# A change to a kernel

A Trainium2 kernel in Tile. Each change is traced through the code before it is run; then its result is given, and at the end why.

## The inputs

From the reference program:

~~~python
D_MODEL = 1024
BATCH = 1
SEQ = 512
DEPTH = 2
N_MIXERS = 2
N_GLA_LAYERS = (DEPTH + 1) // 2
N_SWA_LAYERS = DEPTH // 2
GLA_HEADS = 4
GLA_DK = D_MODEL // 2
GLA_DV = D_MODEL
GLA_HK = GLA_DK // GLA_HEADS
GLA_HV = GLA_DV // GLA_HEADS
GLA_GATE_RANK = 16
GLA_GATE_NORMALIZER = 16.0
GLA_CHUNK = 64
GLA_IN = 2 * GLA_DK + 2 * GLA_DV + GLA_GATE_RANK
SWA_HEAD_DIM = 64
SWA_Q_HEADS = D_MODEL // SWA_HEAD_DIM
SWA_GROUP = 8
SWA_KV_HEADS = SWA_Q_HEADS // SWA_GROUP
SWA_WINDOW = 128
SWA_BLOCK = SWA_WINDOW
SWA_IN = (SWA_Q_HEADS + 2 * SWA_KV_HEADS) * SWA_HEAD_DIM
D_FF = 4 * D_MODEL
NORM_EPS = 1e-6
DEPTH_2 = 1
CONV_CH = D_MODEL
CONV_WIDTH = 31
N_HEADS = 16
HEAD_DIM = 64
ATTN_DIM = N_HEADS * HEAD_DIM
DILATION_GROUPS = ((128, 1), (512, 4), (2048, 16))
ATTN_BLOCK = 128
D_FF_2 = 2816
FFN_CONV_WIDTH = 3
EPS = 1e-6
SPLITS = (2 * CONV_CH, 2 * CONV_CH + ATTN_DIM, 2 * CONV_CH + 2 * ATTN_DIM, 2 * CONV_CH + 3 * ATTN_DIM)
_drawn_inputs = setup_inputs
def setup_inputs(seed=0):
    out = dict(first_inputs(seed))
    for name, value in second_inputs(seed + 1).items():
        if name != "x":
            out[name + "_2"] = value
    return out
def setup_inputs(seed=0):
    import zlib
    import numpy as np
    out = dict(_drawn_inputs(seed))
    spreads = {}
    factors = {'gla_b_gate_up': 8.0,
     'swa_sinks': 7.848,
     'gate_b_2': 8.0,
     'conv_b_2': 8.0,
     'conv_norm_g_2': 3.541,
     'q_norm_g_2': 8.0,
     'k_norm_g_2': 8.0,
     'ffn_conv_b_2': 7.807}
    for name, (base, spread) in spreads.items():
        noise = np.random.default_rng([zlib.crc32(name.encode()), seed]).standard_normal(out[name].shape)
        drawn = base * np.exp(spread * noise) if base else spread * noise
        out[name] = __import__('jax').numpy.asarray(drawn.astype(out[name].dtype))
    for name, factor in factors.items():
        out[name] = (out[name] * factor).astype(out[name].dtype)
    return out
~~~

## The kernel

This version passes the check below. Parts that the changes do not touch are left out, as marked.

~~~python
# ... lines 1 to 5 stand in the diff
from concourse._compat import with_exitstack
F32 = mybir.dt.float32
F32R = mybir.dt.float32r
AF = mybir.ActivationFunctionType
ALU = mybir.AluOpType
AX = mybir.AxisListType
PSUM = bass.MemoryType.PSUM
P = 128
D = 1024
T = 512
NB = T // P
# ... lines 17 to 19 left out
FULL = (0, T)
HALVES = ((0, T // 2), (T // 2, T))
C_ID, C_UL, C_M, C_SWA, C_SEL, C_DIL, C_LNC = 0, 128, 384, 512, 768, 1024, 1536
# ... lines 23 to 28 left out
    same = (i // 64) == (j // 64)
# ... lines 30 to 45 left out
        self.chunks, self.run, self.ticks = chunks, run, ticks
class Task:
    def __init__(self, gen, rate):
        self.gen, self.rate, self.credit = gen, rate, 0.0
        self.done = False
    def step(self):
        try:
            next(self.gen)
        except StopIteration:
            self.done = True
    def drain(self):
# ... lines 57 to 63 stand in the diff
        def pool(name, bufs, **kw):
            return ctx.enter_context(tc.tile_pool(name=name, bufs=bufs, **kw))
        self.const = pool("const", 1)
        self.sml = pool("sml", 2)
        self.stage = pool("stage", self.N_ST)
        self.work = pool("work", self.N_T)
        self.halo = pool("halo", self.N_H)
# ... lines 71 to 73 left out
        self.items = []
        self.tasks = []
        self.pieces = deque()
        self.stages = deque()
        self.quota = 0.0
# ... lines 79 to 84 stand in the diff
    def t(self, pool, shape, tag, dt=F32, bufs=None):
        kw = {} if bufs is None else {"bufs": bufs}
        return pool.tile(shape, dt, tag=tag, name=self.name(tag), **kw)
    def w(self, dt=F32):
        return self.work.tile([P, T], dt, tag="w", name=self.name("w"))
    def small(self, n, tag):
        return self.t(self.sml, [P, n], tag)
    def pair(self):
        return (self.w(F32R), self.w(F32R))
    def acc(self):
        return self.t(self.mm, [P, T], "acc")
    def ps(self):
        return self.t(self.aux, [P, T], "aux")
# ... lines 98 to 103 stand in the diff
        for i, (w, k0, nk, c0) in enumerate(specs):
            at = 0
            while at < nk:
                kt = min(KU, nk - at)
                it.chunks.append((w, k0 + at * P, c0, kt, at, i))
                at += kt
        self.items.append(it)
        return it
    def plan(self):
        for it in self.items:
# ... lines 114 to 120 left out
    def stage_in(self):
        if not self.stages:
            return
        st = self.stages.popleft()
        w, k0, c0, kt, at, i = st["ch"]
# ... lines 126 to 128 left out
    def piece(self):
        it, st, a, b = self.pieces.popleft()
        w, k0, c0, kt, at, i = st["ch"]
        hi, lo = self.pair()
        n = (b - a) * 256
# ... lines 134 to 140 stand in the diff
        it.left -= 1
        if b == kt:
            self.stage_in()
    def pump(self, w=1.0):
        self.quota += w * self.per_tick
        while self.quota >= 1 and self.pieces and self.pieces[0][0] is self.next:
            self.quota -= 1
            self.piece()
    def task(self, gen, rate=1.0):
        t = Task(gen, rate)
        self.tasks.append(t)
        return t
    def tick(self, w=1.0):
        for t in list(self.tasks):
            t.credit += w * t.rate
            while t.credit >= 1 and not t.done:
                t.credit -= 1
                t.step()
        self.tasks = [t for t in self.tasks if not t.done]
    def go(self):
        for i, it in enumerate(self.items):
# ... lines 162 to 168 left out
    def mmF(self, ps, w, i, s, xs, seg, ks=range(8), first=True, last=True):
        a, b = seg
        todo = []
        c = slice(s * P, s * P + P)
        for k in ks:
# ... lines 174 to 180 stand in the diff
        for k in ks:
# ... lines 182 to 188 stand in the diff
        f = (seg[1] - seg[0]) / T * len(ks) / 8
        self.pump(f)
        evac(n, ps, seg)
        self.tick(f)
    def tileT(self, w, i, xs, b, evac, ks=range(8)):
        ps = self.acc()[:, :256]
        self.mmT(ps, w, i, xs, b, ks)
        f = 0.5 * len(ks) / 8
        self.pump(f)
        evac(b, ps)
        self.tick(f)
    def itemsF(self, w, c0, nt, xs, evac, k0=0, nk=8):
        for n in range(0, nt, 2):
            def run(wt, n=n):
# ... lines 203 to 239 stand in the diff
        self.nc.vector.tensor_scalar(out=v[:, :n], in0=src, scalar1=scale, scalar2=EPS, op0=ALU.mult, op1=ALU.add)
# ... lines 241 to 254 stand in the diff
    nc = B.nc
    const = B.const
    cst = const.tile([P, C_DIL], F32, tag="cst", name="cst")
    nc.sync.dma_start(out=cst[:, :P], in_=I["consts"][:, 0:P])
    B.ident = ident = cst[:, C_ID:C_ID + P]
    B.ones = const.tile([P, 1], F32, tag="ones", name="ones")
    nc.vector.memset(B.ones, 1.0)
    B.mhalf = const.tile([P, 32], F32, tag="mhalf", name="mhalf")
    nc.gpsimd.memset(B.mhalf, -0.5)
    xT = const.tile([P, 8, T], F32, tag="xT", name="xT")
    cols = {}
    def vec_group(items, tag, eng):
        st = B.w()
        at = 0
        for key, ap in items:
# ... lines 270 to 273 left out
        ps = B.ps()
# ... lines 275 to 277 left out
        for key, ap in items:
# ... lines 279 to 287 left out
    def params2():
# ... lines 289 to 292 left out
        fw = I["ffn_conv_w_2"][0].rearrange("k (t p) -> (k t) p", p=P)
        vec_group([("fwA", fw[0:88])], "vec5", nc.sync)
        vec_group([("fwB", fw[88:132])], "vec6", nc.sync)
    gcol = lambda name, l: cols[name][:, 8 * l:8 * l + 8]
# ... lines 297 to 330 stand in the diff
        ex, qk, vs, sgs = {}, {}, {}, {}
        def start_block(b):
            blk = slice(b * P, (b + 1) * P)
            ss = B.small(2, "xss")
            for hf in range(2):
                x = S["x"][b][hf]
                pt = B.ps()
                for j in range(4):
                    nc.tensor.transpose(pt[:, j * P:(j + 1) * P], x[:, j * P:(j + 1) * P], ident)
                nc.vector.tensor_copy(xT[:, hf * 4:hf * 4 + 4, blk], pt.rearrange("p (j q) -> p j q", j=4))
                for j in range(hf * 4, hf * 4 + 4):
                    hi, lo = xs[j]
                    split_scaled(hi[:, blk], lo[:, blk], xT[:, j, blk], gcol("mix_pre", 0)[:, j:j + 1])
            for hf in range(2):
                q = B.w()
                nc.scalar.activation(out=q, in_=S["x"][b][hf], func=AF.Square, accum_out=ss[:, hf:hf + 1])
            nc.vector.tensor_tensor(out=ss[:, 0:1], in0=ss[:, 0:1], in1=ss[:, 1:2], op=ALU.add)
            B.rsqrt(st["r"][:, b:b + 1], ss[:, 0:1], 1.0 / D, 1)
        def ev_v(h):
            def f(b, ps):
                if b == 0:
                    vs[h] = [B.w(), B.w()]
                nc.scalar.activation(out=vs[h][b // 2][:, (b % 2) * 256:(b % 2) * 256 + 256], in_=ps, func=AF.Copy, scale=st["r"][:, b:b + 1])
            return f
        def ev_g(h):
            def f(b, ps):
# ... lines 357 to 364 stand in the diff
                nc.gpsimd.tensor_tensor(out=sg, in0=th[:, :256], in1=S["gnb"], op=ALU.mult)
# ... lines 366 to 376 stand in the diff
            setup2()
            B.tileT(wt, 1, xs, NB - 1, ev_g(0))
            st["R"] = B.w()
            B.bc_sbuf(st["R"], st["r"], FULL)
            lw = {}
            hi, lo = S["lw"]
# ... lines 383 to 425 left out
                nc.gpsimd.tensor_tensor(out=x, in0=x, in1=st["R"], op=ALU.mult)
# ... lines 427 to 443 left out
        def core(h):
# ... lines 445 to 507 left out
            for e in range(2):
# ... lines 509 to 511 left out
                hl = B.pair()
                B.split(hl[0], hl[1], pt)
                o.append(hl)
        def setup():
# ... lines 516 to 532 left out
        def setup2():
# ... lines 534 to 536 left out
            hi, lo = [B.w(F32R), B.w(F32R)], [B.w(F32R), B.w(F32R)]
# ... lines 538 to 558 left out
        kk = ev_k(0)
# ... lines 560 to 568 left out
            k2(n, ps, seg)
            if n == 0:
                launch(2)
# ... lines 572 to 606 stand in the diff
            nb = (seg[1] - seg[0]) // P
            c = B.small(2, "c")
# ... lines 609 to 616 stand in the diff
        us = [[] for _ in range(NCH)]
        def ev_up(ch):
            def f(n, ps, seg):
# ... lines 620 to 622 left out
                hi, lo = us[ch][n]
# ... lines 624 to 634 left out
        def ev_down(n, ps, seg):
            yw = S["yw"][n]
# ... lines 637 to 641 left out
        def down(ch):
            for c in range(0, 8, 4):
                def run(wt, c=c):
                    for n in range(4):
                        B.tileF(wt, n // 2, n % 2, us[ch], c + n, ev_first if ch == 0 else ev_down, ks=range(4))
                B.add([(w_down, ch * 512, 4, c * P), (w_down, ch * 512, 4, c * P + 256)], run, 2)
        def ev_last(n, ps, seg):
# ... lines 649 to 657 stand in the diff
            r2, r4, c = B.small(2, "r2"), B.small(2, "r4"), B.small(2, "c")
            r = st["r"][:, a // P:b // P]
            nc.vector.tensor_tensor(out=r2, in0=r, in1=r, op=ALU.mult)
            nc.vector.tensor_tensor(out=r4, in0=r2, in1=r2, op=ALU.mult)
# ... lines 662 to 670 left out
        uu = []
        r0 = (NCH - 2) * 512
        def run(wt):
            uu.extend(us[NCH - 2] + us[NCH - 1])
            for n in range(4):
# ... lines 676 to 683 stand in the diff
            self.queue, self.mid, self.stop = deque(), [], False
        def gen(self):
            while True:
                for m in self.mid:
                    m[0] += 1
                if self.mid and self.mid[0][0] >= self.l1 + self.l2:
                    self.stages[2](*self.mid.pop(0)[1:])
                for m in self.mid:
                    if m[0] == self.l1:
                        m[2] = self.stages[1](*m[1:])
                if self.queue:
                    q = self.queue.popleft()
                    self.mid.append([0, q, self.stages[0](q)])
                elif not self.mid and self.stop:
                    return
                yield
    def swa(st, o, w, sinks):
        xs = st["xs"]
        S = {}
        po = {}
        def t0(a):
# ... lines 705 to 732 stand in the diff
            for e in range(2):
                for kk in range(2):
# ... lines 735 to 741 stand in the diff
                nc.scalar.activation(out=v2(pt), in_=v2(pq), func=AF.Copy)
            else:
                nc.scalar.activation(out=pt, in_=pq, func=AF.Copy)
            return pt
        def t2(a, pt):
# ... lines 747 to 758 left out
            if b == NB - 1:
                hl = B.pair()
                B.split(hl[0], hl[1], po[j])
                o.append(hl)
        pipe = Pipe((t0, t1, t2), 4, 3)
        def setup():
            S["bq8"] = B.t(B.sml, [P, 8], "bq8", bufs=1)
# ... lines 766 to 779 stand in the diff
            S["v"] = B.w()
# ... lines 781 to 812 stand in the diff
        S = {}
        cv, o, tha, mb, ms, cs = {}, [], {}, {}, [], []
        po = {}
        def setup():
# ... lines 817 to 830 left out
        def t0(a):
            hp, b, q, k, v = a
            n = (b + 1) * P
            if b == 0:
                S["bias"] = []
                for e in range(2):
                    slope = 2.0 ** (-8.0 * (2 * hp + e + 1) / 16)
                    t = B.w()
                    nc.scalar.activation(out=t, in_=S["dil"], func=AF.Copy, scale=-slope)
# ... lines 840 to 849 stand in the diff
                    out=s[e][:, :n], in0=pp[e][:, :n], in1=S["bias"][e][:, T - n:], scale=1.0, scalar=-3.0e38, op0=ALU.add, op1=ALU.max, accum_out=mx[:, e:e + 1])
            nc.vector.tensor_scalar(out=mx, in0=mx, scalar1=-1.0, scalar2=None, op0=ALU.mult)
            for e in range(2):
# ... lines 853 to 859 stand in the diff
            n = (b + 1) * P
            pt = []
            for e in range(2):
                pq = B.ps()
# ... lines 864 to 869 left out
        def t2(a, pt):
# ... lines 871 to 877 left out
            if b == NB - 1:
                hl = B.pair()
                B.split(hl[0], hl[1], po[hp])
                o.append(hl)
        pipe = Pipe((t0, t1, t2), 2, 1)
        def ev_qkv(g, i):
            def f(b, ps):
                if (g, i) not in S:
                    S[g, i] = [B.w(), B.w()]
                dst = S[g, i][b // 2][:, (b % 2) * 256:(b % 2) * 256 + 256]
                nc.scalar.activation(out=dst, in_=ps, func=AF.Copy, scale=st["r"][:, b:b + 1])
                if i:
                    if (g, "ss") not in S:
                        S[g, "ss"] = B.small(32, "qss")
                    q = B.w()
                    nc.scalar.activation(out=q[:, :256], in_=dst, func=AF.Square)
                    c = (i - 1) * 16 + b * 4
                    nc.vector.tensor_reduce(out=S[g, "ss"][:, c:c + 4], in_=q[:, :256].rearrange("p (h d) -> p h d", d=64), axis=AX.X, op=ALU.add)
                if i == 2 and b == NB - 1:
                    B.task(prep(g), 1.0)
            return f
        def prep(g):
# ... lines 900 to 902 left out
            tr = {}
            for i in (1, 2):
                for hf in range(2):
                    t = S[g, i][hf].rearrange("p (c d) -> p c d", d=64)
                    c = (i - 1) * 16 + hf * 8
                    nc.vector.tensor_tensor(out=t, in0=t, in1=rs[:, c:c + 8].unsqueeze(2).to_broadcast([P, 8, 64]), op=ALU.mult)
            yield
            for s in range(2):
                for i in (1, 2):
                    pq = B.ps()
# ... lines 913 to 921 stand in the diff
                S["task"] = B.task(pipe.gen(), 1.0)
        def ev_gate(n, ps, seg):
            th = S["th", n] = B.w()
            nc.vector.tensor_tensor(out=th, in0=ps, in1=st["R"], op=ALU.mult)
            nc.scalar.activation(out=th, in_=th, func=AF.Tanh, scale=0.5)
        def ev_val(n, ps, seg):
            th = S["th", n]
            a = B.t(B.halo, [P, T + 32], "halo")
            nc.vector.memset(a[:, 0:30], 0.0)
            nc.vector.tensor_tensor(out=a[:, 30:30 + T], in0=ps, in1=st["R"], op=ALU.mult)
            nc.vector.scalar_tensor_tensor(out=a[:, 30:30 + T], in0=th, scalar=1.0, in1=a[:, 30:30 + T], op0=ALU.add, op1=ALU.mult)
# ... lines 933 to 944 stand in the diff
                j, a = S["convs"].popleft()
                c = cv[j] = B.w()
                nc.scalar.activation(out=c, in_=a[:, 30:30 + T], func=AF.Identity, scale=cwt[:, 30, j:j + 1], bias=cols["conv_b_2"][:, j:j + 1])
                for k in range(30):
# ... lines 949 to 958 stand in the diff
            Rc = B.w()
            B.bc_sbuf(Rc, r, FULL)
            yield
            for j in range(8):
# ... lines 963 to 966 left out
                hl = B.pair()
# ... lines 968 to 973 left out
            nc.vector.tensor_tensor(out=t, in0=ps, in1=st["R"], op=ALU.mult)
# ... lines 975 to 977 left out
            nc.vector.tensor_tensor(out=t, in0=ps, in1=st["R"], op=ALU.mult)
# ... lines 979 to 981 left out
        def ev_ya(n, ps, seg):
            t = tha[n]
            nc.vector.scalar_tensor_tensor(out=t, in0=t, scalar=1.0, in1=ps, op0=ALU.add, op1=ALU.mult)
            nc.vector.scalar_tensor_tensor(out=t, in0=t, scalar=0.5, in1=mb[n], op0=ALU.mult, op1=ALU.add)
            hl = B.pair()
            B.split(hl[0], hl[1], t)
            ms.append(hl)
# ... lines 989 to 1000 stand in the diff
            B.rsqrt(nst["r"], B.tok_sum(nst["acc"], FULL), 1.0 / D, NB)
            yield
            nst["R"] = B.w()
            B.bc_sbuf(nst["R"], nst["r"], FULL)
        QKV = (4096, 2048, 3072)
# ... lines 1006 to 1013 stand in the diff
            if g:
                for i in range(3):
                    B.itemT(w, QKV[i] + 256 * g, xs, ev_qkv(g, i))
# ... lines 1017 to 1020 left out
        for n in range(0, 8, 2):
            def run(wt, n=n):
                for s in range(2):
                    B.tileF(wt, 0, s, xs, n + s, ev_gb)
                if n == 0:
                    pipe.stop = True
                    S["task"].drain()
                for s in range(2):
                    B.tileF(wt, 1, s, o, n + s, ev_yb)
                if n == 4:
                    S["conv"].drain()
# ... lines 1032 to 1034 left out
        def run_c(wt):
            S["cn"].drain()
# ... lines 1037 to 1042 left out
    def ffn2(st):
        xs = st["xs"]
        wu, wd = I["w_up_2"][0], I["w_down_2"][0]
        S = {}
# ... lines 1047 to 1061 left out
            nc.vector.tensor_tensor(out=y[:, 2:2 + T], in0=ps, in1=st["R"], op=ALU.mult)
# ... lines 1063 to 1072 left out
        def ev_val(n, ps, seg):
# ... lines 1074 to 1079 left out
            hl = B.pair()
# ... lines 1081 to 1086 left out
        def down(i0, n, last):
            for cp in range(2):
                def run(wt, cp=cp):
                    u = [us[i] for i in range(i0, i0 + n)]
                    for c in range(2):
                        def ev(b, ps, c=c):
                            o = xo[b][cp][:, c * 256:(c + 1) * 256]
                            nc.vector.tensor_tensor(out=o, in0=o, in1=ps, op=ALU.add)
                            if last:
                                cc = cp * 512 + c * 256
                                nc.sync.dma_start(out=out[0, b * P:(b + 1) * P, cc:cc + 256], in_=o)
# ... lines 1098 to 1100 left out
        chunks = [(0, 4), (4, 4), (8, 4), (12, 4), (16, 4), (20, 2)]
        for c, (i0, n) in enumerate(chunks):
            up(i0, n)
            if c:
                down(*chunks[c - 1], False)
# ... lines 1106 to 1121 stand in the diff
        params1()
        params2()
# ... lines 1124 to 1130 stand in the diff
    g_setup()
    setup1_at = b_setup1
    S1 = [x for x in B.items if x.chunks[0][2] == 4096 and x.chunks[0][0].tensor is I["w_in_2"].tensor][0]
    r0 = S1.run
# ... lines 1135 to 1165 left out
~~~

## The check

Each version is built for the chip and then run in the instruction-level simulator with its race detector on. The run must end, and the outputs must be finite and agree with the reference within bounds. A version can fail by a data race, a semaphore race, a deadlock, NaN or inf, wrong values, a read of memory that it has not written, or a refusal by the build. The simulator fills memory that was never written with NaN and refuses most reads of bytes that still belong to an earlier tile. Tile gives a tile its slot at its first write; tiles of one tag take their slots in the order in which the code first writes them, while other ready work may be reordered; a deadlock over slots is found when the kernel is built.

## Change 1, to the kernel above

~~~diff
--- before.py
+++ after.py
@@ -1,5 +1,5 @@
 from collections import deque
-from contextlib import ExitStack
+from contextlib import ExitStack, nullcontext
 import concourse.bass as bass
 import concourse.tile as tile
 from concourse import mybir
@@ -57,7 +57,10 @@
         while not self.done:
             self.step()
 class Body:
-    N_T, N_ST, N_H = 73, 4, 4
+    URGENT = 300
+    EARLY = 200
+    PW = ((2, 0), (0, 2))
+    N_T, N_ST, N_H = 72, 4, 5
     def __init__(self, ctx, tc):
         self.tc, self.nc = tc, tc.nc
         self.n = 0
@@ -79,6 +82,9 @@
         self.per_tick = 0.0
         self.lo_pat = [self.nc.vector]
         self.lo_i = 0
+        self.strict = False
+        self.steps = []
+        self.waiting = deque()
     def name(self, s):
         self.n += 1
         return f"{s}_{self.n}"
@@ -98,6 +104,21 @@
     def split(self, hi, lo, src, eng=None):
         self.nc.scalar.activation(out=hi, in_=src, func=AF.Copy)
         (eng or self.nc.vector).tensor_tensor(out=lo, in0=src, in1=hi.bitcast(F32), op=ALU.subtract)
+    def stack(self, h, l):
+        t = self.w(F32R)
+        self.move((t[64:, :], h[64:, :]), (t[:64, :], l[64:, :]), (h[64:, :], l[:64, :]))
+        return h, t
+    def twice(self, h):
+        t = self.w(F32R)
+        self.move((t[:64, :], h[64:, :]), (t[64:, :], h[64:, :]), (h[64:, :], h[:64, :]))
+        return h, t
+    def move(self, *pairs):
+        for o, i in pairs:
+            self.nc.sync.dma_start(out=o.bitcast(F32), in_=i.bitcast(F32))
+    def scores(self, ps, q, e, blk, kh, kl, k0, n):
+        c = slice(blk * P, blk * P + P)
+        self.nc.tensor.matmul(ps, lhsT=q[e][:, c], rhs=kh[e][:, k0:k0 + n], start=True, stop=False)
+        self.nc.tensor.matmul(ps, lhsT=q[e][:, c], rhs=kl[e][:, k0:k0 + n], start=False, stop=True)
     def add(self, specs, run, ticks):
         it = Item([], run, ticks)
         it.w, it.own = {}, False
@@ -134,7 +155,8 @@
         eng = self.lo_pat[self.lo_i % len(self.lo_pat)]
         self.lo_i += 1
         src = st["t"][:, a:b, :].rearrange("p t n -> p (t n)")
-        self.split(hi[:, :n], lo[:, :n], src, eng)
+        with self.tc.high_priority(self.EARLY):
+            self.split(hi[:, :n], lo[:, :n], src, eng)
         for k in range(a, b):
             s = slice((k - a) * 256, (k - a + 1) * 256)
             it.w[at + k, i] = (hi[:, s], lo[:, s])
@@ -174,7 +196,30 @@
             (wh, wl), (xh, xl) = w[k, i], xs[k]
             todo += [(wh[:, c], xh[:, a:b]), (wl[:, c], xh[:, a:b]), (wh[:, c], xl[:, a:b])]
         for n, (l, r) in enumerate(todo):
-            self.nc.tensor.matmul(ps, lhsT=l, rhs=r, start=first and n == 0, stop=last and n == len(todo) - 1)
+            i = self.nc.tensor.matmul(ps, lhsT=l, rhs=r, start=first and n == 0, stop=last and n == len(todo) - 1)
+            if n == 0:
+                self.lead(i)
+            if n == len(todo) // 2 - 1:
+                self.step()
+        self.step()
+    def mmPair(self, h, w, i, xs, seg, ks):
+        a, b = seg
+        todo = []
+        c = [slice(s * P, s * P + P) for s in range(2)]
+        for k in ks:
+            (wh, wl), (xh, xl) = w[k, i], xs[k]
+            for s in range(2):
+                todo += [(s, wh[:, c[s]], xh[:, a:b]), (s, wl[:, c[s]], xh[:, a:b])]
+        for k in ks:
+            (wh, wl), (xh, xl) = w[k, i], xs[k]
+            for s in range(2):
+                todo += [(s, wh[:, c[s]], xl[:, a:b])]
+        for n, (s, l, r) in enumerate(todo):
+            i = self.nc.tensor.matmul(h[s], lhsT=l, rhs=r, start=n == 2 * s, stop=n >= len(todo) - 2)
+            if n == 0:
+                self.lead(i)
+            if n % 12 == 11:
+                self.step()
     def mmT(self, ps, w, i, xs, blk, ks=range(8)):
         todo = []
         s = slice(blk * P, blk * P + P)
@@ -182,7 +227,34 @@
             (wh, wl), (xh, xl) = w[k, i], xs[k]
             todo += [(xh[:, s], wh), (xh[:, s], wl), (xl[:, s], wh)]
         for n, (l, r) in enumerate(todo):
-            self.nc.tensor.matmul(ps, lhsT=l, rhs=r, start=n == 0, stop=n == len(todo) - 1)
+            i = self.nc.tensor.matmul(ps, lhsT=l, rhs=r, start=n == 0, stop=n == len(todo) - 1)
+            if n == 0:
+                self.lead(i)
+            if n == len(todo) // 2 - 1:
+                self.step()
+        self.step()
+    def lead(self, i):
+        if self.strict:
+            self.tc.keep_in_program_order(i)
+    def urgent(self):
+        return self.tc.high_priority(self.URGENT) if self.strict else nullcontext()
+    def when(self, st, seg, f):
+        self.waiting.append((lambda: st is None or seg in st["ready"], f))
+        self.check()
+    def check(self):
+        while self.waiting and self.waiting[0][0]():
+            with self.urgent():
+                self.waiting.popleft()[1]()
+    def flush(self):
+        while self.waiting:
+            self.step()
+    def step(self):
+        for t in list(self.steps):
+            t.step()
+        self.steps = [t for t in self.steps if not t.done]
+        self.check()
+    def soon(self, gen):
+        self.steps.append(Task(gen, 1.0))
     def tileF(self, w, i, s, xs, n, evac, seg=FULL, ks=range(8)):
         ps = self.acc()[:, :seg[1] - seg[0]]
         self.mmF(ps, w, i, s, xs, seg, ks)
@@ -203,37 +275,56 @@
                 for s in range(2):
                     self.tileF(wt, 0, s, xs, n + s, evac, ks=range(nk))
             self.add([(w, k0, nk, c0 + n * P)], run, 2 * nk / 8)
-    def itemHalves(self, specs, xs, evac, after=None, nk=8):
+    def itemHalves(self, specs, xs, evac, after=None, nk=8, opens=False, st=None):
         def run(wt):
             for seg in HALVES:
                 for i in range(len(specs)):
-                    for s in range(2):
-                        self.tileF(wt, i, s, xs, 2 * i + s, evac, seg, range(nk))
+                    if i == 0 and not opens:
+                        h = [self.acc()[:, :256] for _ in range(2)]
+                        self.mmPair(h, wt, i, xs, seg, range(nk))
+                    else:
+                        ps = self.acc()
+                        h = [ps[:, s * 256:s * 256 + 256] for s in range(2)]
+                        for s in range(2):
+                            self.mmF(h[s], wt, i, s, xs, seg, range(nk))
+                    self.pump(nk / 8 * self.PW[not opens][seg != HALVES[0]])
+                    def ev(i=i, h=h, seg=seg):
+                        for s in range(2):
+                            evac(2 * i + s, h[s], seg)
+                    self.when(st, seg, ev)
+                    self.tick(nk / 8)
                 if after is not None:
-                    after(seg)
+                    self.when(st, seg, lambda seg=seg: after(seg))
+                self.strict = True
+            self.flush()
+            self.strict = opens
         self.add(specs, run, 2 * len(specs) * nk / 8)
     def itemT(self, w, c0, xs, evac):
         def run(wt):
             for b in range(NB):
                 self.tileT(wt, 0, xs, b, evac)
         self.add([(w, 0, 8, c0)], run, 2)
-    def sq_add(self, acc, j, src, seg, bias=None):
+    def sq_add(self, acc, key, src, seg, bias=None, eng=None):
         nc = self.nc
         a, b = seg
         kw = {} if bias is None else {"bias": bias}
-        if j == 0 or j == 7:
-            nc.scalar.activation(out=acc[j // 7][:, a:b], in_=src, func=AF.Square, **kw)
+        if key not in acc:
+            acc[key] = [self.w(), set()]
+        t, begun = acc[key]
+        if seg not in begun and FULL not in begun:
+            begun.add(seg)
+            nc.scalar.activation(out=t[:, a:b], in_=src, func=AF.Square, **kw)
         else:
-            s = self.w()
+            s = self.t(self.halo, [P, T + 32], "halo")
             nc.scalar.activation(out=s[:, :b - a], in_=src, func=AF.Square, **kw)
-            nc.gpsimd.tensor_tensor(out=acc[0][:, a:b], in0=acc[0][:, a:b], in1=s[:, :b - a], op=ALU.add)
+            (eng or nc.gpsimd).tensor_tensor(out=t[:, a:b], in0=t[:, a:b], in1=s[:, :b - a], op=ALU.add)
     def tok_sum(self, acc, seg):
         a, b = seg
         ps = self.ps()
         nb = (b - a) // P
         for i in range(nb):
-            for n, t in enumerate(acc):
-                self.nc.tensor.matmul(ps[:, i:i + 1], lhsT=t[:, a + i * P:a + (i + 1) * P], rhs=self.ones, start=n == 0, stop=n == len(acc) - 1)
+            for n, (t, _) in enumerate(acc.values()):
+                self.lead(self.nc.tensor.matmul(ps[:, i:i + 1], lhsT=t[:, a + i * P:a + (i + 1) * P], rhs=self.ones, start=n == 0, stop=n == len(acc) - 1))
         return ps[:, :nb]
     def rsqrt(self, out, src, scale, n):
         v = self.small(32, "rsv")
@@ -241,14 +332,14 @@
         self.nc.gpsimd.tensor_tensor(out=out, in0=v[:, :n], in1=self.mhalf[:, :n], op=ALU.pow)
     def bcast(self, ps, r, nb):
         for i in range(nb):
-            self.nc.tensor.matmul(ps[:, i * P:(i + 1) * P], lhsT=r[:, i:i + 1].to_broadcast([P, P]), rhs=self.ident, start=True, stop=True)
+            self.lead(self.nc.tensor.matmul(ps[:, i * P:(i + 1) * P], lhsT=r[:, i:i + 1].to_broadcast([P, P]), rhs=self.ident, start=True, stop=True))
     def bc_sbuf(self, R, r, seg):
         a, b = seg
         ps = self.ps()
         self.bcast(ps, r[:, a // P:b // P], (b - a) // P)
         self.nc.scalar.activation(out=R[:, a:b], in_=ps[:, :b - a], func=AF.Copy)
     def state(self):
-        return {"xs": [], "c": {}}
+        return {"xs": [], "ready": set()}
 @with_exitstack
 def body(ctx: ExitStack, tc: tile.TileContext, I: dict, out: bass.AP):
     B = Body(ctx, tc)
@@ -297,34 +388,46 @@
     def split_scaled(hi, lo, src, g):
         nc.scalar.activation(out=hi, in_=src, func=AF.Copy, scale=g)
         nc.vector.scalar_tensor_tensor(out=lo, in0=src, scalar=g, in1=hi.bitcast(F32), op0=ALU.mult, op1=ALU.subtract)
+    SL = {HALVES[0]: (0, 1, 9, 2), HALVES[1]: (1, 2, 4, 2)}
     def closing(st, yw, acc, coef, post_g, next_g, seg, want_R):
         a, b = seg
         nb = (b - a) // P
+        for _ in range(SL[seg][0]):
+            yield
         c = coef(B.tok_sum(acc, seg), seg)
-        yield
+        for _ in range(SL[seg][1]):
+            yield
         pc = B.ps()
         B.bcast(pc, c, nb)
         if not st["xs"]:
             st["xs"] += [B.pair() for _ in range(8)]
-            st["acc"] = (B.w(), B.w())
+            st["acc"] = {}
             st["r"] = B.small(NB, "r")
         for j in range(8):
-            d = B.w()
+            d = B.t(B.halo, [P, T + 32], "halo")
             nc.vector.scalar_tensor_tensor(out=d[:, :b - a], in0=yw[j][:, a:b], scalar=post_g()[:, j:j + 1], in1=pc[:, :b - a], op0=ALU.mult, op1=ALU.mult)
             (nc.vector if j % 2 else nc.gpsimd).tensor_tensor(out=xT[:, j, a:b], in0=xT[:, j, a:b], in1=d[:, :b - a], op=ALU.add)
+            nc.scalar.activation(out=st["xs"][j][0][:, a:b], in_=xT[:, j, a:b], func=AF.Copy, scale=next_g()[:, j:j + 1])
         for j in range(8):
             hi, lo = st["xs"][j]
-            split_scaled(hi[:, a:b], lo[:, a:b], xT[:, j, a:b], next_g()[:, j:j + 1])
-        for j in range(8):
-            B.sq_add(st["acc"], j, xT[:, j, a:b], seg)
-        for _ in range(1 if want_R else 8):
-            yield
-        B.rsqrt(st["r"][:, a // P:b // P], B.tok_sum(st["acc"], seg), 1.0 / D, nb)
-        if want_R:
-            yield
-            if "R" not in st:
-                st["R"] = B.w()
-            B.bc_sbuf(st["R"], st["r"], seg)
+            nc.vector.scalar_tensor_tensor(out=lo[:, a:b], in0=xT[:, j, a:b], scalar=next_g()[:, j:j + 1], in1=hi.bitcast(F32)[:, a:b], op0=ALU.mult, op1=ALU.subtract)
+        def norm():
+            for _ in range(SL[seg][2] if want_R else 16):
+                yield
+            for j in range(8):
+                B.sq_add(st["acc"], j % 2 if want_R else 0, xT[:, j, a:b], seg, None, nc.vector if want_R and j % 2 else None)
+            for _ in range(1):
+                yield
+            ts = B.tok_sum(st["acc"], seg)
+            B.rsqrt(st["r"][:, a // P:b // P], ts, 1.0 / D, nb)
+            for _ in range(SL[seg][3]):
+                yield
+            if want_R:
+                if "R" not in st:
+                    st["R"] = B.w()
+                B.bc_sbuf(st["R"], st["r"], seg)
+            st["ready"].add(seg)
+        yield from norm()
     def gla(st, o, w, w_gu, b_gu, g_norm):
         xs = st["xs"]
         S = {}
@@ -357,8 +460,6 @@
                 if b == 0:
                     sgs[h] = [B.w(), B.w()]
                 sg = sgs[h][b // 2][:, (b % 2) * 256:(b % 2) * 256 + 256]
-                if b == 0 and h == 0:
-                    pass
                 th = B.w()
                 nc.scalar.activation(out=th[:, :256], in_=ps, func=AF.Tanh, scale=S["rh"][:, b:b + 1])
                 nc.vector.scalar_tensor_tensor(out=th[:, :256], in0=th[:, :256], scalar=1.0, in1=ps, op0=ALU.add, op1=ALU.mult)
@@ -366,11 +467,11 @@
             return f
         def run0(wt):
             for b in range(NB):
-                start_block(b)
-                nc.vector.tensor_scalar(out=S["rh"][:, b:b + 1], in0=st["r"][:, b:b + 1], scalar1=0.5, scalar2=None, op0=ALU.mult)
                 if b < 2:
                     for _ in range(4):
                         B.piece()
+                start_block(b)
+                nc.vector.tensor_scalar(out=S["rh"][:, b:b + 1], in0=st["r"][:, b:b + 1], scalar1=0.5, scalar2=None, op0=ALU.mult)
                 B.tileT(wt, 0, xs, b, ev_v(0))
                 if b:
                     B.tileT(wt, 1, xs, b - 1, ev_g(0))
@@ -572,35 +673,30 @@
         B.itemsF(w, 768, 2, xs, k23)
         B.itemT(w, 1024 + 768, xs, ev_v(3))
         B.itemT(w, 2048 + 768, xs, with_launch(ev_g(3), 3, 3))
-        return setup, setup2, lambda: [S[h].drain() for h in range(3)], lambda: S[3].drain()
-    def out_proj(w, o, most, rest, n_most, bias, post_g, next_g, st, want_R):
+        return setup, setup2, lambda n: [S[h].drain() for h in range(n // 2)]
+    def out_proj(w, o, need, cuts, bias, post_g, next_g, st, want_R):
         S = {}
         def evac(n, ps, seg):
             a, b = seg
             bb = None if bias is None else bias()[:, n:n + 1]
             if n == 0:
                 S["yw"] = [B.w() for _ in range(8)]
-                S["acc"] = (B.w(), B.w())
+                S["acc"] = {}
             if bias is None:
                 nc.scalar.activation(out=S["yw"][n][:, a:b], in_=ps, func=AF.Copy)
             else:
                 nc.scalar.activation(out=S["yw"][n][:, a:b], in_=ps, func=AF.Identity, bias=bb)
-            B.sq_add(S["acc"], n, ps, seg, bb)
+            B.sq_add(S["acc"], int(n == 7), ps, seg, bb, nc.vector if n == 6 else None)
         def run(wt):
-            most()
-            pss = []
-            for n in range(3):
-                ps = B.acc()
-                B.mmF(ps, wt, n // 2, n % 2, o, FULL, range(n_most), last=False)
-                B.pump(n_most / 8)
-                B.tick(n_most / 8)
-                pss.append(ps)
-            rest()
-            for n in range(3):
-                B.mmF(pss[n], wt, n // 2, n % 2, o, FULL, range(n_most, 8), first=False)
-                B.pump(1 - n_most / 8)
-                evac(n, pss[n], FULL)
-                B.tick(1 - n_most / 8)
+            pss = [B.acc() for _ in range(3)]
+            for a, b in zip((0,) + cuts, cuts + (8,)):
+                need(b)
+                for n in range(3):
+                    B.mmF(pss[n], wt, n // 2, n % 2, o, FULL, range(a, b), first=a == 0, last=b == 8)
+                    B.pump((b - a) / 8)
+                    if b == 8:
+                        evac(n, pss[n], FULL)
+                    B.tick((b - a) / 8)
             B.tileF(wt, 1, 1, o, 3, evac)
         B.add([(w, 0, 8, 0), (w, 0, 8, 256)], run, 4)
         def coef(ps, seg):
@@ -609,8 +705,8 @@
             B.rsqrt(c[:, :nb], ps, 1.0 / D, nb)
             return c
         def after(seg):
-            S["t"] = B.task(closing(st, S["yw"], S["acc"], coef, post_g, next_g, seg, want_R), 2.0)
-        B.itemHalves([(w, 0, 8, 512), (w, 0, 8, 768)], o, lambda n, ps, seg: evac(n + 4, ps, seg), after)
+            B.soon(closing(st, S["yw"], S["acc"], coef, post_g, next_g, seg, want_R))
+        B.itemHalves([(w, 0, 8, 512), (w, 0, 8, 768)], o, lambda n, ps, seg: evac(n + 4, ps, seg), after, opens=True)
     def mlp(st, w_up, w_down, post_g, next_g, nst, want_R):
         S = {}
         NCH = 8
@@ -649,9 +745,9 @@
             a, b = seg
             yw = S["yw"][n][:, a:b]
             if n == 0:
-                S["acc"] = (B.w(), B.w())
+                S["acc"] = {}
             nc.vector.tensor_tensor(out=yw, in0=yw, in1=ps, op=ALU.add)
-            B.sq_add(S["acc"], n, yw, seg)
+            B.sq_add(S["acc"], int(n == 7), yw, seg, None, nc.vector if n == 6 else None)
         def coef(ps, seg):
             a, b = seg
             nb = (b - a) // P
@@ -676,8 +772,8 @@
                 B.tileF(wt, n // 2, n % 2, uu, n, ev_last)
         B.add([(w_down, r0, 8, 0), (w_down, r0, 8, 256)], run, 4)
         def after(seg):
-            B.task(closing(nst, S["yw"], S["acc"], coef, post_g, next_g, seg, want_R), 2.0)
-        B.itemHalves([(w_down, r0, 8, 512), (w_down, r0, 8, 768)], uu, lambda n, ps, seg: ev_last(n + 4, ps, seg), after)
+            B.soon(closing(nst, S["yw"], S["acc"], coef, post_g, next_g, seg, want_R))
+        B.itemHalves([(w_down, r0, 8, 512), (w_down, r0, 8, 768)], uu, lambda n, ps, seg: ev_last(n + 4, ps, seg), after, opens=True)
     class Pipe:
         def __init__(self, stages, l1, l2):
             self.stages, self.l1, self.l2 = stages, l1, l2
@@ -705,28 +801,26 @@
             j, b, q = a
             g = j // 4
             lo = 0 if b else 128
-            s = B.w()
-            mx, sm, es = B.t(B.sml, [P, 2], "amx", bufs=4), B.t(B.sml, [P, 2], "asm", bufs=4), B.t(B.sml, [P, 2], "aes", bufs=4)
-            pp = [B.ps(), B.ps()]
+            s = [B.w(), B.w()]
+            mx, sm = B.t(B.sml, [P, 2], "amx", bufs=4), B.t(B.sml, [P, 2], "asm", bufs=4)
+            pp = B.ps()
             for e in range(2):
-                rows = slice(64 * e, 64 * e + 64)
-                nc.tensor.matmul(pp[e][:, lo:256], lhsT=q[rows, b * P:(b + 1) * P], rhs=S["kd"][g][rows, (b - 1) * P + lo:(b + 1) * P], start=True, stop=True)
+                nc.gpsimd.tensor_copy(s[e][:, 256:257], S["nsk"][:, 2 * j + e:2 * j + e + 1])
+                B.scores(pp[:, e * 256:e * 256 + 256], q, e, b, S["kd"][g], S["kl"][g], max(b - 1, 0) * P, 256)
             for e in range(2):
                 nc.vector.tensor_tensor_reduce(
-                    out=s[:, e * 256 + lo:e * 256 + 256], in0=pp[e][:, lo:256], in1=cst[:, C_SWA + lo:C_SWA + 256],
-                    scale=1.0, scalar=S["snk"][:, 2 * j + e:2 * j + e + 1], op0=ALU.add, op1=ALU.max, accum_out=mx[:, e:e + 1])
-            nc.vector.tensor_tensor(out=es, in0=S["snk"][:, 2 * j:2 * j + 2], in1=mx, op=ALU.subtract)
-            nc.vector.tensor_scalar(out=mx, in0=mx, scalar1=-1.0, scalar2=None, op0=ALU.mult)
+                    out=s[e][:, lo:256], in0=pp[:, e * 256:e * 256 + 256 - lo], in1=cst[:, C_SWA + lo:C_SWA + 256],
+                    scale=-1.0, scalar=S["nsk"][:, 2 * j + e:2 * j + e + 1], op0=ALU.add, op1=ALU.min, accum_out=mx[:, e:e + 1])
             for e in range(2):
-                c = slice(e * 256 + lo, e * 256 + 256)
-                nc.scalar.activation(out=s[:, c], in_=s[:, c], func=AF.Exp, bias=mx[:, e:e + 1], accum_out=sm[:, e:e + 1])
-            nc.scalar.activation(out=es, in_=es, func=AF.Exp)
-            nc.vector.tensor_tensor(out=sm, in0=sm, in1=es, op=ALU.add)
+                nc.scalar.activation(out=s[e][:, lo:257], in_=s[e][:, lo:257], func=AF.Exp, scale=-1.0, bias=mx[:, e:e + 1], accum_out=sm[:, e:e + 1])
             nc.vector.reciprocal(out=sm, in_=sm)
             for e in range(2):
-                c = slice(e * 256 + lo, e * 256 + 256)
-                nc.vector.tensor_scalar(out=s[:, c], in0=s[:, c], scalar1=sm[:, e:e + 1], scalar2=None, op0=ALU.mult)
+                if NRM[e]:
+                    nc.scalar.activation(out=s[e][:, lo:256], in_=s[e][:, lo:256], func=AF.Copy, scale=sm[:, e:e + 1])
+                else:
+                    nc.vector.tensor_scalar(out=s[e][:, lo:256], in0=s[e][:, lo:256], scalar1=sm[:, e:e + 1], scalar2=None, op0=ALU.mult)
             return s
+        NRM = (0, 0)
         def t1(a, s):
             j, b, q = a
             pq = B.ps()
@@ -735,7 +829,7 @@
                     if b == 0 and kk == 0:
                         continue
                     c = slice(e * 256 + kk * P, e * 256 + kk * P + P)
-                    nc.tensor.transpose(pq[:, c], s[:, c], ident)
+                    nc.tensor.transpose(pq[:, c], s[e][:, kk * P:kk * P + P], ident)
             pt = B.w()
             if b == 0:
                 v2 = lambda t: t.rearrange("p (e k q) -> p e k q", e=2, k=2)[:, :, 1, :]
@@ -766,14 +860,17 @@
             nc.vector.tensor_scalar(out=S["bq8"], in0=cols["swa_b_in"][:, 0:8], scalar1=0.125, scalar2=None, op0=ALU.mult)
             S["snk"] = B.t(B.sml, [P, 16], "snk", bufs=1)
             nc.sync.dma_start(out=S["snk"], in_=sinks.partition_broadcast(P))
+            S["nsk"] = B.t(B.sml, [P, 16], "nsk", bufs=1)
+            nc.vector.tensor_scalar(out=S["nsk"], in0=S["snk"], scalar1=-1.0, scalar2=None, op0=ALU.mult)
         def ready():
-            S["kd"] = []
+            S["kd"], S["kl"] = [], []
             for g in range(2):
                 ps = B.ps()
                 nc.tensor.matmul(ps, lhsT=cst[:, C_SEL + g * P:C_SEL + (g + 1) * P], rhs=S["kT"], start=True, stop=True)
-                t = B.w()
-                nc.scalar.activation(out=t, in_=ps, func=AF.Copy)
-                S["kd"].append(t)
+                kh, kl = B.pair()
+                B.split(kh, kl, ps)
+                S["kd"].append((kh, kh))
+                S["kl"].append((kl, kl))
             pv = B.ps()
             for b in range(NB):
                 nc.tensor.transpose(pv[:, b * P:(b + 1) * P], S["vT"][:, b * P:(b + 1) * P], ident)
@@ -781,32 +878,36 @@
             nc.vector.tensor_copy(S["v"], pv)
             for j in range(2):
                 pipe.queue.extend((j, b, S["q", j]) for b in range(NB))
-            S["task"] = B.task(pipe.gen(), 4.0)
+            S["task"] = B.task(pipe.gen(), 3.0)
         def ev(n, ps, seg):
             a, b = seg
             key = ["kT", "vT", ("q", 0), ("q", 1)][n] if n < 4 else ("q", n - 2)
             if key not in S:
-                S[key] = B.w()
-            t = S[key][:, a:b]
-            nc.vector.tensor_tensor(out=t, in0=ps, in1=st["R"][:, a:b], op=ALU.mult)
+                S[key] = B.w() if n < 2 else B.pair()
+            t = S[key][:, a:b] if n < 2 else B.w()[:, :b - a]
             if n < 2:
+                nc.vector.tensor_tensor(out=t, in0=ps, in1=st["R"][:, a:b], op=ALU.mult)
                 nc.scalar.activation(out=t, in_=t, func=AF.Identity, bias=cols["swa_b_in"][:, 8 + n:9 + n])
             else:
-                nc.scalar.activation(out=t, in_=t, func=AF.Identity, scale=0.125, bias=S["bq8"][:, n - 2:n - 1])
+                bq = S["bq8"][:, n - 2:n - 1]
+                h, l = S[key][0][:, a:b], S[key][1][:, a:b]
+                nc.vector.scalar_tensor_tensor(out=t, in0=ps, scalar=0.125, in1=st["R"][:, a:b], op0=ALU.mult, op1=ALU.mult)
+                nc.scalar.activation(out=h, in_=t, func=AF.Identity, bias=bq)
+                nc.vector.scalar_tensor_tensor(out=l, in0=t, scalar=bq, in1=h.bitcast(F32), op0=ALU.add, op1=ALU.subtract)
+                if b == T:
+                    S[key] = B.stack(*S[key])
             if n >= 4:
                 pipe.queue.extend((n - 2, b_, S[key]) for b_ in range(NB))
         def after(seg):
             if seg[1] == T:
                 ready()
-        B.itemHalves([(w, 0, 8, 1024), (w, 0, 8, 0)], xs, ev, after)
+        B.itemHalves([(w, 0, 8, 1024), (w, 0, 8, 0)], xs, ev, after, st=st)
         B.itemsF(w, 256, 6, xs, lambda n, ps, seg: ev(n + 4, ps, seg))
-        def most():
-            while len(o) < 6:
+        def need(n):
+            pipe.stop = n == 8
+            while len(o) < n:
                 S["task"].step()
-        def rest():
-            pipe.stop = True
-            S["task"].drain()
-        return setup, most, rest
+        return setup, need
     def block2(st, nst):
         xs = st["xs"]
         w = I["w_in_2"][0]
@@ -840,10 +941,14 @@
                     nc.gpsimd.tensor_tensor(out=t, in0=t, in1=S["lnc"], op=ALU.add)
                     S["bias"].append(t)
             mx, sm = B.t(B.sml, [P, 2], "amx", bufs=4), B.t(B.sml, [P, 2], "asm", bufs=4)
-            pp = [B.ps(), B.ps()]
+            m = max(n, 256)
+            if b < 2:
+                pp = B.ps()
+                pp = [pp[:, :256], pp[:, 256:]]
+            else:
+                pp = [B.ps(), B.ps()]
             for e in range(2):
-                rows = slice(64 * e, 64 * e + 64)
-                nc.tensor.matmul(pp[e][:, :n], lhsT=q[rows, b * P:(b + 1) * P], rhs=k[rows, :n], start=True, stop=True)
+                B.scores(pp[e][:, :m], q, e, b, k[0], k[1], 0, m)
             s = [B.w(), B.w()]
             for e in range(2):
                 nc.vector.tensor_tensor_reduce(
@@ -853,7 +958,7 @@
                 nc.scalar.activation(out=s[e][:, :n], in_=s[e][:, :n], func=AF.Exp, bias=mx[:, e:e + 1], accum_out=sm[:, e:e + 1])
             nc.vector.reciprocal(out=sm, in_=sm)
             for e in range(2):
-                nc.vector.tensor_scalar(out=s[e][:, :n], in0=s[e][:, :n], scalar1=sm[:, e:e + 1], scalar2=None, op0=ALU.mult)
+                nc.scalar.activation(out=s[e][:, :n], in_=s[e][:, :n], func=AF.Copy, scale=sm[:, e:e + 1])
             return s
         def t1(a, s):
             b = a[1]
@@ -913,9 +1018,9 @@
                     for b in range(NB):
                         c = (b % 2) * 256 + s * P
                         nc.tensor.transpose(pq[:, b * P:(b + 1) * P], S[g, i][b // 2][:, c:c + P], ident)
-                    t = B.w()
-                    nc.scalar.activation(out=t, in_=pq, func=AF.Copy, scale=S["qkg"][:, i - 1:i])
-                    tr[i] = t
+                    hl = B.pair()
+                    split_scaled(hl[0], hl[1], pq, S["qkg"][:, i - 1:i])
+                    tr[i] = B.stack(*hl) if i == 1 else [B.twice(t) for t in hl]
                 pipe.queue.extend((2 * g + s, b, tr[1], tr[2], S[g, 0]) for b in range(NB))
                 yield
             if g == 0:
@@ -933,12 +1038,12 @@
             S["convs"].append((n, a))
             if n == 0:
                 S["conv"] = B.task(conv(), S_CONV)
-        S_CONV = 1.0
+        S_CONV = 1.1
         S["convs"] = deque()
         S["cdone"] = 0
         def conv():
             cwt = S["cwt"]
-            S["cacc"] = (B.w(), B.w())
+            S["cacc"] = {}
             while S["cdone"] < 8:
                 while not S["convs"]:
                     yield
@@ -949,10 +1054,9 @@
                     nc.vector.scalar_tensor_tensor(out=c, in0=a[:, k:k + T], scalar=cwt[:, k, j:j + 1], in1=c, op0=ALU.mult, op1=ALU.add)
                     if k % 5 == 4:
                         yield
-                B.sq_add(S["cacc"], j, c, FULL)
+                B.sq_add(S["cacc"], 0, c, FULL)
                 S["cdone"] += 1
         def conv_norm():
-            r = B.small(NB, "r2")
             r = B.t(B.sml, [P, NB], "cr", bufs=1)
             B.rsqrt(r, B.tok_sum(S["cacc"], FULL), 1.0 / D, NB)
             yield
@@ -989,12 +1093,12 @@
         def ev_out(n, ps, seg):
             if n == 0:
                 nst["xs"] += [B.pair() for _ in range(8)]
-                nst["acc"] = (B.w(), B.w())
+                nst["acc"] = {}
                 nst["r"] = B.small(NB, "r")
             nc.vector.scalar_tensor_tensor(out=xT[:, n, :], in0=ps, scalar=0.5, in1=xT[:, n, :], op0=ALU.mult, op1=ALU.add)
             hi, lo = nst["xs"][n]
             split_scaled(hi, lo, xT[:, n, :], cols["norm2_g_2"][:, n:n + 1])
-            B.sq_add(nst["acc"], n, xT[:, n, :], FULL)
+            B.sq_add(nst["acc"], n // 4, xT[:, n, :], FULL)
             if n == 7:
                 B.task(norm_end(), 2.0)
         def norm_end():
@@ -1006,8 +1110,18 @@
         def run0(wt):
             for b0 in (0, 2):
                 for i in range(2):
+                    ps = B.acc()
                     for b in (b0, b0 + 1):
-                        B.tileT(wt, i, xs, b, ev_qkv(0, i))
+                        B.mmT(ps[:, (b % 2) * 256:(b % 2) * 256 + 256], wt, i, xs, b)
+                        B.pump(0.5)
+                    def ev(i=i, ps=ps, b0=b0):
+                        for b in (b0, b0 + 1):
+                            ev_qkv(0, i)(b, ps[:, (b % 2) * 256:(b % 2) * 256 + 256])
+                    B.when(st, HALVES[b0 // 2], ev)
+                    B.tick(1.0)
+                B.strict = True
+            B.flush()
+            B.strict = False
         B.add([(w, 0, 8, QKV[0]), (w, 0, 8, QKV[1])], run0, 4)
         B.itemT(w, QKV[2], xs, ev_qkv(0, 2))
         for g in range(4):
@@ -1106,16 +1220,15 @@
         down(*chunks[-1], True)
     sts = [B.state() for _ in range(6)]
     o1, o2 = [], []
-    g_setup, g_setup2, most, rest = gla(sts[0], o1, I["gla_w_in"][0], I["gla_w_gate_up"][0], I["gla_b_gate_up"][0], I["gla_g_norm"][0])
+    g_setup, g_setup2, need = gla(sts[0], o1, I["gla_w_in"][0], I["gla_w_gate_up"][0], I["gla_b_gate_up"][0], I["gla_g_norm"][0])
     post = lambda n, l: (lambda: gcol(n, l))
-    out_proj(I["gla_w_out"][0], o1, most, rest, 6, None, post("ln_mix_post", 0), post("ln_mlp_pre", 0), sts[1], False)
+    out_proj(I["gla_w_out"][0], o1, need, (6,), None, post("ln_mix_post", 0), post("ln_mlp_pre", 0), sts[1], False)
     mlp(sts[1], I["mlp_w_up"][0], I["mlp_w_down"][0], post("ln_mlp_post", 0), post("mix_pre", 1), sts[2], True)
-    s_setup, most, rest = swa(sts[2], o2, I["swa_w_in"][0], I["swa_sinks"][0])
-    out_proj(I["swa_w_out"][0], o2, most, rest, 6, lambda: cols["swa_b_out"], post("ln_mix_post", 1), post("ln_mlp_pre", 1), sts[3], False)
+    s_setup, need = swa(sts[2], o2, I["swa_w_in"][0], I["swa_sinks"][0])
+    out_proj(I["swa_w_out"][0], o2, need, (4, 6), lambda: cols["swa_b_out"], post("ln_mix_post", 1), post("ln_mlp_pre", 1), sts[3], False)
     mlp(sts[3], I["mlp_w_up"][1], I["mlp_w_down"][1], post("ln_mlp_post", 1), lambda: cols["norm1_g_2"], sts[4], True)
     b_setup, b_setup1 = block2(sts[4], sts[5])
     ffn2(sts[5])
-    it = {}
     first = B.items[0].run
     def run_first(wt):
         first(wt)
@@ -1124,7 +1237,6 @@
         s_setup()
         b_setup()
     B.items[0].run = run_first
-    k = next(i for i, x in enumerate(B.items) if x.chunks and x.chunks[0][0] is None) if False else None
     B.items[0].own = True
     B.items[0].lo = B.items[1].lo = [nc.gpsimd]
     B.plan()
~~~

### Trace

1. The hunks, in order.
- Import and constants: `nullcontext`; tag `w` goes from 73 to 72 slots, tag `halo` from 4 to 5.
- `strict`, `steps`, `waiting`: trace-time Python state.
- `stack`, `twice`, `move`: SBUF-to-SBUF DMAs between partition halves of F32R tiles, through `bitcast(F32)`. `scores`: two F32R matmuls, K=128.
- `piece`: priority only.
- `mmF`, `mmT`, `mmPair`: `lead` and `step` inside the matmul loops; `mmPair` uses two `acc` tiles.
- `itemHalves`: two 256-column groups share one `acc` bank; evacuation is deferred through `when`.
- `sq_add`, `tok_sum`: `acc` becomes a dict; scratch moves to `halo`.
- `closing`: `d` moves to `halo`; hi and lo are written apart; `ready` is set at the end.
- `gla`, `out_proj`, `mlp`: `piece` moved earlier; `need` with `cuts`; `soon` replaces `task`.
- `swa`: negated scores with the sink in column 256; one `aux` bank for both heads; split k, stacked q.
- `block2`: `scores` with `m = max(n, 256)`; deferred `run0`.

2. SBUF size. One `w` slot less is 2048 bytes per partition; one `halo` slot more is 544 × 4 = 2176; `nsk` adds 64 and `aes` leaves. The net change is near +64 bytes. The total cannot be formed, since `stage_in` is left out.

3. `stack(h, l)`: are the halves right? Rows 0-63 hold head 0, rows 64-127 head 1. `t[64:] = h[64:]`, `t[:64] = l[64:]`, then `h[64:] = l[:64]`. So h = [h0; l0] and t = [l1; h1]. The third DMA overwrites what the first reads; both accesses are on tile h, and Tile records the write-after-read and waits on it. `twice(h)` gives [h0; h0] and [h1; h1]. In `scores`, [h0; l0] against [kh; kh] gives (h0+l0)·kh, and the second matmul adds (h0+l0)·kl. The product is complete. For SWA, `S["kd"][g] = (kh, kh)` rests on `C_SEL` doubling the head over both halves, which the old `S["kd"][g][rows, ...]` for both e required.

4. Is the DMA legal? Both sides are `bitcast(F32)`, so no dtype differs. The Trainium skill, "DMA: Bandwidth & Descriptors", says a float32r destination always casts and needs the GpSimd queue; the bitcast keeps the copy plain on the sync queue. Does the build accept an F32R matmul operand last written by a DMA as F32? The Trainium skill does not say; this stays open.

5. SWA `t0`. For b=0: `lo=128`, `k0=0`, 256 columns written; `in0=pp[:, e*256:e*256+128]` holds keys 0-127, against mask columns 128-255. For b=1: `k0=0`, keys 0-255. For b=3: `k0=256`, keys 256-511, inside T=512. The reduce writes s = -(score+mask) and `mx` = min(-sink, min s) = -max. Exp computes exp(-s + mx) = exp(score - max). Column 256, written by GpSimd from `nsk` in SBUF, gives exp(sink - max), and `accum_out` includes it. The range `lo:257` is fully written. The mask constant is left out; a masked entry gives exp of a large negative value, 0. `t1` reads `s[e][:, kk*P:...]` and skips kk=0 at b=0. `nsk` is written in `setup`, in item 0.

6. Two groups in one bank. The Trainium skill, "PSUM — Partial Sum Buffer", says a start flag clears the written-bits of the whole bank but not its data. In `t0`, e=0 runs start then stop before e=1 starts, so the finished data survives. The same holds for `mmF(h[0])` then `mmF(h[1])`, and for `mmT` in `run0`. Both readers follow the last write. Could a `step` inside `mmF` write the bank? `tok_sum` and `bcast` use `aux` tiles. In `mmPair`, `todo[0]` is (s=0, n=0) and `todo[2]` is (s=1, n=2), so `start=n == 2*s` hits each first matmul, on separate tiles; the last two entries are s=0 and s=1.

7. `out_proj`. GLA, cuts (6,): ranges (0,6), (6,8); `need(6)` drains `S[0..2]`, `need(8)` drains `S[0..3]`. SWA: (0,4), (4,6), (6,8); `need` steps the pipe until `len(o)` reaches n, and `stop` turns true only at 8. The generator cannot end early, as it returns only with queue and mid empty. `evac` keys: n=0 starts key 0 on FULL, n=1..6 add, n=7 starts key 1 per half. `mlp` has the same pattern with `ev_last`. In `ev_out`, keys 0 and 1 start at n=0 and n=4.

8. When does `closing` run? In an `opens=True` item `st is None`, so `ev` and `after` run at once. Closing of half 0 (`SL` (0,1,9,2)) does `tok_sum` at step 1 and the body at step 2, inside the first `mmF` of half 1; `yw[:, 0:256]` is complete. The item leaves `strict` true and half 1 pending. Its body needs 1+2 yields, so it runs at step 4 of the next item. Half 1 of that item has 8 steps in all at most: `mmPair` has 48 entries and steps at n=11, 23, 35, 47.

9. Does the next item read `xs` half 1 before step 4? In SWA, half 0 gives 4 steps in `mmPair` and 4 in two `mmF`; half 1 follows, with `xs` written. In `block2.run0`, b0=0 gives four `mmT` with 2 steps each; b=2 comes after step 8. `ev` reading `st["R"]` or `st["r"]` waits on `ready`. For `mlp`, the first item is in lines left out (620-634, 662-670). It is unchanged and passes no `st`. If it is an `itemHalves`, half 0 yields at least 4 steps before half 1. `st["r"]` is read in `coef` at the end of the mlp, long after 16 yields. The key `"c"` removed from `state()` has no printed reader.

10. Do deferred evacuations exhaust `acc` slots? Half 0 has used 6 further steps in its own item (8 steps, body at 2), leaving about 3+1+2 yields, so `ready` arrives near step 7 of SWA. By then three `acc` tiles are live: two from `mmPair`, one from i=1. `out_proj` already held three. Half 1: body at step 4, then 4, 1 and 2 yields, `ready` at step 11, inside the second `mmPair` (steps 9-12). Its evacuations then run on queueing, with at most three tiles live. `bufs` of `mm` is left out.

11. Slot pressure. SWA now holds two `s` tiles per stage, pairs for q, k and an extra `t`, with one `w` slot fewer, while scratch left for `halo`. `d` and `s` in `halo` are released at once; the conv's `a` tiles share five slots with `sq_add(S["cacc"], 0, ...)`. If five `a` tiles queue, the scratch waits only on an older `a`: the slot of j is free once its 30 taps are done, which precedes `sq_add`. The `w` peak cannot be counted from the printed lines.

12. `block2.t0`. b=0: m=256, keys 0-255 computed, 128 read; b=1: m=256, shared bank; b=2: 384 and b=3: 512, own banks. `k[0][e]` and `k[1][e]` are the doubled hi and lo. `split_scaled` reads one PSUM input.

13. Weighing. No fault is certain on the printed lines. The open risks are a slot deadlock under `keep_in_program_order` with 72 slots, then a refusal of DMA-written F32R operands. The riskiest new access is the half-1 read of `xs` after the deferred `closing`; `SL[HALVES[1]] = (1, 2, ...)` places the write at step 4, before it. The forecast is a pass.

Verdict before the run: it passes the check (chance of passing: 66 in 100).

### Result

The version passed the check.

## Why change 1 passed

A near version failed with a data race:

~~~text
PsumBankConflict: PSUM bank conflict (core 0): PE WRITE(aux_1283_6268) and the earlier PE WRITE(aux_1283_6268) both use PSUM bank 3, partitions 0-31, and nothing orders them: the earlier instruction is PE instruction #3473 and engine PE is only synchronized with PE instructions through #3441. PSUM collision: two Tensor Engine matmuls from different row tiles (stationary operands at SBUF partitions 0 and 64, tiling mode 64x128) write the same PSUM bank quadrant (partitions 0-127 and 0-127) without ordering. The PE array runs different row tiles of one tiling mode concurrently; on trn2 this is NRT error 1004 (PSUM_COLLISION) at 4 or more fp32 columns per matmul and silently wrong sums at 1-2 c [cut]
~~~

From that version to this one (the hunks that bear on the fault; 4 others are left out):

~~~diff
--- before.py
+++ after.py
@@ -117,7 +117,7 @@
             self.nc.sync.dma_start(out=o.bitcast(F32), in_=i.bitcast(F32))
     def scores(self, ps, q, e, blk, kh, kl, k0, n):
-        c, r = slice(blk * P, blk * P + P), slice(64 * e, 64 * e + 64)
+        c = slice(blk * P, blk * P + P)
         self.nc.tensor.matmul(ps, lhsT=q[e][:, c], rhs=kh[e][:, k0:k0 + n], start=True, stop=False)
-        self.nc.tensor.matmul(ps, lhsT=q[e][r, c], rhs=kl[r, k0:k0 + n], start=False, stop=True)
+        self.nc.tensor.matmul(ps, lhsT=q[e][:, c], rhs=kl[e][:, k0:k0 + n], start=False, stop=True)
     def add(self, specs, run, ticks):
         it = Item([], run, ticks)
@@ -873,5 +871,5 @@
                 B.split(kh, kl, ps)
                 S["kd"].append((kh, kh))
-                S["kl"].append(kl)
+                S["kl"].append((kl, kl))
             pv = B.ps()
             for b in range(NB):
@@ -951,5 +949,5 @@
                 pp = [B.ps(), B.ps()]
             for e in range(2):
-                B.scores(pp[e][:, :m], q, e, b, k[:2], k[2], 0, m)
+                B.scores(pp[e][:, :m], q, e, b, k[0], k[1], 0, m)
             s = [B.w(), B.w()]
             for e in range(2):
@@ -1023,5 +1021,5 @@
                     hl = B.pair()
                     split_scaled(hl[0], hl[1], pq, S["qkg"][:, i - 1:i])
-                    tr[i] = B.stack(*hl) if i == 1 else B.twice(hl[0]) + (hl[1],)
+                    tr[i] = B.stack(*hl) if i == 1 else [B.twice(t) for t in hl]
                 pipe.queue.extend((2 * g + s, b, tr[1], tr[2], S[g, 0]) for b in range(NB))
                 yield
~~~

The most fragile place is the single `aux` bank that both heads now share: `pp = B.ps()` in SWA `t0`, and `pp = [pp[:, :256], pp[:, 256:]]` for `b < 2` in `block2`. The Trainium skill, "PSUM — Partial Sum Buffer", states the rule: TensorE writes from different row tiles of one tiling mode into one bank and quadrant collide unless software orders them. The near version's second matmul read `lhsT=q[e][r, c], rhs=kl[r, k0:k0 + n]` with `r = slice(64 * e, 64 * e + 64)`. Head 0 ran from partition 0 and head 1 from partition 64, as the message says: "stationary operands at SBUF partitions 0 and 64, tiling mode 64x128", both on `aux_1283_6268`, bank 3. The message does not name the function; the SWA call is likely the first met.

This version reads `lhsT=q[e][:, c], rhs=kl[e][:, k0:k0 + n]`. Every `scores` matmul spans 128 partitions, so no row tile exists and queue order suffices. In `block2`, `[B.twice(t) for t in hl]` puts the low key part on both halves; in SWA, `(kl, kl)` hands both heads one tile whose two halves come from the `C_SEL` matmul, a constant in left-out lines. So the wider product stays right. The kernel before the change also used 64-row operands, but `pp = [B.ps(), B.ps()]` gave each head its own bank. A chip was not run.

The trace in hindsight. Steps 3 and 6 carried the pass. Step 6 tested only the written-bits of the shared bank and never asked about row tiles; K=128 appears in step 1 without being used as the protection.

Step 8's "Half 1 of that item has 8 steps in all at most" holds for SWA: `mmPair` gives 4 steps, two `mmF` give 4, and `flush` adds none, since `ready` is set at step 11; the `mmPair` count given there covers only 4 of the 8. Step 10 is one off in "leaving about 3+1+2 yields, so `ready` arrives near step 7": the first of the 9 yields falls in step 2 itself, so 2+1+2 remain and `ready` arrives at step 6 of SWA; the count of three live `acc` tiles stands.

The pass settles step 4 (DMA-written F32R operands), and the slot doubts of steps 2, 10 and 11. Steps 3 and 5 (`C_SEL`, mask), 9 (first `mlp` item) and 10 (`bufs` of `mm`) rested on left-out lines.

To carry over. When a change merges two matmul outputs into one PSUM tile, check the start partition and row count of every stationary operand that writes it, besides the start flags. Operands from different row tiles of one tiling mode, such as partitions 0 and 64 with 64 rows each, must not write one bank and quadrant without an explicit order.
